# A change to a kernel

A Trainium2 kernel in Tile for eight cores. Each change is traced through the code before it is run; then its result is given, and at the end why.

## The inputs

From the reference program:

~~~python
D_MODEL = 1024
BATCH = 1
SEQ = 1024
DEPTH = 1
MEM_LEN = 256
HEAD_DIM = 64
NSA_HEADS = 16
NSA_KV_GROUPS = 4
NSA_HPG = NSA_HEADS // NSA_KV_GROUPS
CMP_LEN = 32
CMP_STRIDE = 16
CMP_HIDDEN = 256
SEL_BLOCK = 64
SEL_TOPK = 8
WINDOW = 512
Q_BLOCK = 128
ROPE_THETA = 500000.0
ROPE_DIM = HEAD_DIM // 4
RNN_WIDTH = D_MODEL
RNN_BLOCKS = 16
RNN_BLOCK_DIM = RNN_WIDTH // RNN_BLOCKS
CONV_WIDTH = 4
RGLRU_C = 8.0
XATTN_HEADS = 4
XATTN_WIDTH = XATTN_HEADS * HEAD_DIM
D_FF = 4 * D_MODEL
N_BRANCHES = 3
RMS_EPS = 1e-6
NSA_Q = NSA_HEADS * HEAD_DIM
NSA_KV = NSA_KV_GROUPS * HEAD_DIM
NSA_GATES = NSA_HEADS * 3
IN_WIDTHS = (NSA_Q, NSA_KV, NSA_KV, NSA_KV, NSA_KV, NSA_KV, NSA_KV, NSA_GATES,
             RNN_WIDTH, RNN_WIDTH, XATTN_WIDTH, N_BRANCHES * D_MODEL)
D_IN = sum(IN_WIDTHS)
kernel_name = "hybrid_nsa_rglru_gated_block"
~~~

The reference program's inputs, by name, type and shape, before any split over the cores:

~~~text
x: bfloat16 [1, 1024, 1024]
mem: bfloat16 [1, 256, 1024]
g_mix: bfloat16 [1, 1024]
w_in: bfloat16 [1, 1024, 7984]
cmp_pos_k: bfloat16 [1, 32, 64]
cmp_pos_v: bfloat16 [1, 32, 64]
w_cmp_k1: bfloat16 [1, 2048, 256]
w_cmp_k2: bfloat16 [1, 256, 64]
w_cmp_v1: bfloat16 [1, 2048, 256]
w_cmp_v2: bfloat16 [1, 256, 64]
conv_w: bfloat16 [1, 4, 1024]
conv_b: bfloat16 [1, 1024]
w_rg_a: bfloat16 [1, 16, 64, 64]
b_rg_a: bfloat16 [1, 1024]
w_rg_i: bfloat16 [1, 16, 64, 64]
b_rg_i: bfloat16 [1, 1024]
rg_lambda: bfloat16 [1, 1024]
g_mem: bfloat16 [1, 1024]
w_mem_kv: bfloat16 [1, 1024, 512]
w_xo: bfloat16 [1, 256, 1024]
w_o: bfloat16 [1, 1024, 1024]
g_mlp: bfloat16 [1, 1024]
w_up: bfloat16 [1, 1024, 4096]
w_down: bfloat16 [1, 4096, 1024]
g_final: bfloat16 [1024]
~~~

## The kernel

This version passes the check below. Parts that the changes do not touch are left out, as marked.

~~~python
import numpy as np
import ml_dtypes
from concourse import mybir, bass
D_MODEL, SEQ, HD = 1024, 1024, 64
BF, F32, F32R = mybir.dt.bfloat16, mybir.dt.float32, mybir.dt.float32r
ACT = mybir.ActivationFunctionType
ALU = mybir.AluOpType
AX = mybir.AxisListType
NEG = -1.0e30
EPS = 1e-6
OFF_KC, OFF_VC, OFF_KS, OFF_VS, OFF_KW, OFF_VW = 1024, 1280, 1536, 1792, 2048, 2304
OFF_G, OFF_XR, OFF_GR, OFF_QX, OFF_M = 2560, 2608, 3632, 4656, 4912
K = 1024
def input_shard_spec():
    ch = (None, ("core_a", "core_b", "hbm"))
    return {
        "conv_w": (None, None, ("core_a", "core_b", "hbm")),
        "conv_b": ch, "b_rg_a": ch, "b_rg_i": ch, "rg_lambda": ch,
        "w_rg_a": (None, ("core_a", "core_b", "hbm"), None, None),
        "w_rg_i": (None, ("core_a", "core_b", "hbm"), None, None),
    }
def make_tables():
    inv = 1.0 / (500000.0 ** (np.arange(0, 16, 2, dtype=np.float32) / np.float32(16)))
    def angles(pos):
        ang = pos.astype(np.float32)[:, None] * inv[None, :].astype(np.float32)
        return np.cos(ang).astype(np.float32), np.sin(ang).astype(np.float32)
    b = lambda a: a.astype(ml_dtypes.bfloat16)
    c, s = angles(np.arange(SEQ))
    rope = np.stack([np.concatenate([c, c], 1).T, np.concatenate([-s, s], 1).T]).astype(np.float32)
# ... lines 30 to 37 left out
    for h in range(2):
        tf[h, :, 0:128] = np.eye(128)
        tf[h, :63, 128:160] = np.concatenate([cc, cc, -cs, cs], 1)
        tf[h, :, 160:416] = (np.arange(16)[None, :] < np.arange(16)[:, None]).astype(np.float32).reshape(1, 256)
        for j in range(4):
            t = (2 * j + h) * 128 + q
            keys = 2 * j * 128 + np.arange(256)
            tb[h, :, j * 256:(j + 1) * 256] = np.where(keys[None, :] <= t[:, None], 0.0, NEG)
            n = np.arange(64)
            ok = (16 * n[None, :] + 31 <= t[:, None]) & (n[None, :] < 63)
            tb[h, :, 1536 + j * 64:1600 + j * 64] = np.where(ok, 0.0, NEG)
            if j >= 2:
                keys = (2 * j - 4) * 128 + np.arange(256)
                tb[h, :, 1024 + (j - 2) * 256:1280 + (j - 2) * 256] = np.where(keys[None, :] > t[:, None] - 512, 0.0, NEG)
                sblk = np.arange(16)
                cur = (t // 64)[:, None]
                forced = (sblk == 0)[None, :] | (sblk[None, :] == cur) | (sblk[None, :] == cur - 1)
                future = sblk[None, :] * 64 > t[:, None]
                o = 416 + (j - 2) * 32
                tf[h, :, o:o + 16] = np.where(forced | future, 0.0, 1.0)
                tf[h, :, o + 16:o + 32] = np.where(forced, 1e30, np.where(future, -1e30, 0.0))
            else:
                npad = np.maximum(511 - t, 0)
                tf[h, :, 480 + 2 * j] = np.where(npad > 0, 0.0, -NEG)
                tf[h, :, 481 + 2 * j] = npad
    hot = np.zeros((16, 1024), np.float32)
    for i in range(16):
        hot[i, i * 64:(i + 1) * 64] = 1.0
    return dict(rope=rope, rm=rm, tf=tf, tb=b(tb), hot=hot, idb=b(np.eye(128, dtype=np.float32)))
def kernel(tc, ins, outs):
    nc = tc.nc
    GROUPS = [list(range(8))]
# ... lines 70 to 73 left out
    V, S, PE, P = nc.vector, nc.scalar, nc.tensor, nc.gpsimd
    SP = nc.sync
    w_in = ins["w_in"][0].rearrange("(k p) f -> p k f", p=128)
    with tc.sbuf_pool(name="big", bufs=1) as big, tc.psum_pool(name="ps", bufs=2) as pp, tc.psum_pool(
            name="p1", bufs=1) as p1:
        def T(off, shape, dt, name):
            return big.tile(shape, dt, name=name, offset=int(off))
        def psA(dt=F32, shape=(128, 1024)):
            return pp.tile(list(shape), dt, name="psA", tag="A")
        def psB(dt=F32, shape=(128, 512)):
            return pp.tile(list(shape), dt, name="psB", tag="B")
        def psC(dt=F32, shape=(128, 512)):
            return p1.tile(list(shape), dt, name="psC", tag="C")
        def psO(dt=F32, shape=(128, 512)):
            return p1.tile(list(shape), dt, name="psO", tag="O")
        so = [int(186.75 * K)]
        def small(shape, dt, name):
            n = int(np.prod(shape[1:])) * (2 if dt == BF else 4)
            n = (n + 31) // 32 * 32
            t = T(so[0], shape, dt, name)
            so[0] += n
            assert so[0] <= 212480, (name, so[0])
            return t
        def half_tiles(ap):
            return ap.rearrange("p (j h t) -> p j h t", h=2, t=128)[:, :, bass.ds(hf, 1), :].rearrange("p j h t -> p (j h) t")
        x = ins["x"][0]
        xt = [T((64 + 2 * t) * K, [128, 1024], BF, f"x{t}") for t in range(8)]
        idb = small([128, 128], BF, "idb")
        gmix = small([128, 8], BF, "gmix")
        wcb = T(116 * K, [128, 8, 128], BF, "wcb")
# ... lines 104 to 106 left out
        SP.dma_start(out=xt[0][:], in_=x[0:128, :])
        S.dma_start(out=idb[:], in_=tab["idb"][:, :])
        S.dma_start(out=gmix[:], in_=ins["g_mix"][0].rearrange("(k p) -> p k", p=128))
        for t in range(1, 4):
# ... lines 111 to 121 left out
        CR = T(166.5 * K, [128, 1024], F32, "CR")
        SR = T(170.5 * K, [128, 1024], F32, "SR")
# ... lines 124 to 161 left out
        SP.dma_start(out=kts[64:80, :].bitcast(F32), in_=tab["hot"][:, :])
        memt = [T((182.75 + 2 * i) * K, [128, 1024], BF, f"mem{i}") for i in range(2)]
        for i in range(2):
            SP.dma_start(out=memt[i][:], in_=ins["mem"][0, i * 128:(i + 1) * 128, :])
        gmem = small([128, 8], BF, "gmem")
        SP.dma_start(out=gmem[:], in_=ins["g_mem"][0].rearrange("(k p) -> p k", p=128))
# ... lines 168 to 178 left out
        def rsqrt_mean(out, ss, n):
            V.tensor_scalar(out=ss, in0=ss, scalar1=1.0 / 1024.0, scalar2=EPS, op0=ALU.mult, op1=ALU.add)
            P.tensor_tensor(out=out, in0=ss, in1=expo[:, 0:n], op=ALU.pow)
# ... lines 182 to 186 left out
        def stats(h):
            r = rstd[:, 4 * h:4 * h + 4]
            rsqrt_mean(r, ssq[:, 4 * h:4 * h + 4], 4)
            V.tensor_tensor(out=diag[:, 4 * h:4 * h + 4, :], in0=idf.unsqueeze(1).to_broadcast([128, 4, 128]),
                            in1=r.unsqueeze(2).to_broadcast([128, 4, 128]), op=ALU.mult)
            pr = psC()
            PE.matmul(pr[:], onesr[:], diag[:, 4 * h:4 * h + 4, :], start=True, stop=True)
            S.copy(rbc[:, h * 512:(h + 1) * 512], pr[:])
        for t in range(8):
            S.activation(junk[:], xt[t][:], ACT.Square, accum_out=ssq[:, t:t + 1])
            pt = psB(BF, (128, 8, 128))
            for k in range(8):
                PE.transpose(pt[:, k, :], xt[t][:, k * 128:(k + 1) * 128], idb[:])
            dst = xgb[:, :, t * 128:(t + 1) * 128]
            V.tensor_tensor(out=xg32[:, :, t * 128:(t + 1) * 128], in0=pt[:],
# ... lines 202 to 213 left out
        V.tensor_scalar(out=rown[:], in0=rstd[:].rearrange("p (j h) -> p j h", h=2)[:, :, bass.ds(hf, 1)].rearrange("p j h -> p (j h)"),
                        scalar1=0.5, scalar2=None, op0=ALU.mult)
        def proj(w, c0, rhs):
            ps = psA()
            for i in range(2):
                for k in range(8):
                    PE.matmul(ps[:, i * 512:(i + 1) * 512], w[:, k, c0:c0 + 128], rhs(k, i), start=(k == 0), stop=(k == 7))
            return ps
        seq = lambda k, i: xg32[:, k, i * 512:(i + 1) * 512]
        P.tensor_tensor(out=CR[:], in0=CR[:], in1=rbc[:], op=ALU.mult)
        P.tensor_tensor(out=SR[:], in0=SR[:], in1=rbc[:], op=ALU.mult)
# ... lines 225 to 233 left out
        QT = T(154 * K, [128, 4, 512], F32R, "QT")
# ... lines 235 to 238 left out
        pq = psA()
        v4 = lambda ap: ap.rearrange("p (j t) -> p j t", j=4)
        for c in range(2):
            for k in range(8):
# ... lines 243 to 277 left out
        V.tensor_scalar(out=lam[:, 3:4], in0=prf[:, 7:8], scalar1=-1.0, scalar2=0.0, op0=ALU.mult, op1=ALU.max)
        V.tensor_tensor(out=lam[:, 2:3], in0=lam[:, 2:3], in1=lam[:, 3:4], op=ALU.add)
        V.tensor_scalar(out=lam[:, 4:5], in0=lam[:, 2:3], scalar1=-4.0, scalar2=None, op0=ALU.mult)
        V.tensor_scalar(out=lam[:, 5:6], in0=lam[:, 2:3], scalar1=4.0, scalar2=None, op0=ALU.mult)
        hb = small([128, 2], F32, "hb")
        V.tensor_scalar(out=hb[:], in0=prf[:, 5:7], scalar1=0.5, scalar2=None, op0=ALU.mult)
        mss = small([128, 2], F32, "mss")
        mrs = small([128, 2], F32, "mrs")
        xm = small([128, 4], F32, "xm")
        xs = small([128, 4], F32, "xs")
        vv_ = T(152 * K, [128, 8, 128], BF, "vv_")
        def values(half):
            ps = psB(F32, (128, 4, 128))
            for tt in range(4):
                t = half * 4 + tt
                for k in range(8):
                    PE.matmul(ps[:, tt, :], xgb[:, k, t * 128:(t + 1) * 128], wv[:, k, :], start=(k == 0), stop=(k == 7))
            V.tensor_tensor(out=vv_[:, half * 4:half * 4 + 4, :], in0=ps[:],
                            in1=rstd[:, half * 4:half * 4 + 4].unsqueeze(2).to_broadcast([128, 4, 128]), op=ALU.mult)
        values(0)
        SG = T(162 * K, [128, 4, 268], F32, "SG")
# ... lines 299 to 303 left out
        V.tensor_scalar(out=SG[:], in0=SG[:], scalar1=0.5, scalar2=0.5, op0=ALU.mult, op1=ALU.add)
        kcT = small([64, 64], F32R, "kcT")
        vcb = small([64, 64], BF, "vcb")
        def fill_compress():
# ... lines 308 to 328 left out
                P.tensor_tensor(out=klo[0:64, g], in0=kcvf[0:64, h], in1=khi[0:64, g], op=ALU.subtract)
                yield 1.7
            hid = T(126 * K, [128, 2, 2, 66], F32, "hid")
            zz = lambda r, a, st, sp: PE.matmul(a, zr[r, 0:128], zr[r, 0:132].rearrange("p (a b) -> p a b", a=2), start=st, stop=sp)
            for i in (1, 0):
                ph = psB(F32, (128, 2, 66))
                rows = slice(i * 64, (i + 1) * 64)
                zz(rows, ph[:], True, False)
                n = 0
                for l in range(32):
                    for c in range(2):
                        for src in ((khi, klo) if i == 0 else (khi,)):
                            if l < 16:
                                rhs, dst = src[rows, bass.ds(l, 64, step=16)], ph[:, c, 0:64]
                            else:
                                rhs, dst = src[rows, bass.ds(16 + l, 64, step=16)], ph[:, c, 1:65]
                            PE.matmul(dst, w1[rows, l, c * 128:(c + 1) * 128], rhs, start=False, stop=False)
                            n += 1
                            if n in (32, 64, 96):
                                yield 1.3
                zz(rows, ph[:], False, True)
                V.tensor_copy(hid[:, i], ph[:])
            V.tensor_tensor(out=bia[:], in0=hid[:, :, :, 0], in1=hid[:, :, :, 64], op=ALU.add)
            hh = T(132 * K + 2112, [128, 2, 2, 64], F32, "hh")
            for i in range(2):
                V.tensor_tensor(out=hh[:, i], in0=hid[:, i, :, 1:65], in1=bia[:, i].unsqueeze(2).to_broadcast([128, 2, 64]),
                                op=ALU.add)
            h2 = T(126 * K, [128, 2, 2, 64], F32, "h2")
            V.tensor_tensor(out=h2[:], in0=hh[:], in1=hh[:], op=ALU.mult)
            V.tensor_scalar(out=h2[:], in0=h2[:], scalar1=0.044715, scalar2=1.0, op0=ALU.mult, op1=ALU.add)
            V.tensor_tensor(out=h2[:], in0=h2[:], in1=hh[:], op=ALU.mult)
            yield 0.5
            S.activation(h2[:], h2[:], ACT.Tanh, scale=0.7978845608028654)
            V.tensor_scalar(out=h2[:], in0=h2[:], scalar1=1.0, scalar2=0.5, op0=ALU.add, op1=ALU.mult)
            hidr = T(94784, [128, 2, 2, 64], F32R, "hidr")
            V.tensor_tensor(out=hidr[:], in0=h2[:], in1=hh[:], op=ALU.mult)
            yield 0.5
            pk = psB(F32, (128, 2, 64))
            for i in range(2):
# ... lines 368 to 380 left out
        RF = lambda i, nm: T(64 * K + 4160 * i, [128, 1028], F32, nm)
        RB = lambda i, nm: T(64 * K + 24960 + 2080 * i, [128, 1024], BF, nm)
        def fill_rnn():
            def proj_rnn(i, dst, o=0):
                for hlf in range(2):
                    ps = psB()
                    for k in range(8):
                        PE.matmul(ps[:], wrnn[i][:, k, :], xgb[:, k, hlf * 512:(hlf + 1) * 512], start=(k == 0), stop=(k == 7))
                    V.tensor_tensor(out=dst[:, o + hlf * 512:o + hlf * 512 + 512], in0=ps[:], in1=rbc[:, hlf * 512:hlf * 512 + 512],
                                    op=ALU.mult)
                    yield 1.7
            xr = RF(0, "xr")
            P.memset(xr[:, 0:3], 0.0)
            yield from proj_rnn(0, xr, 3)
            xc = RF(1, "xc")
            P.tensor_scalar(out=xc[:, 0:1024], in0=xr[:, 0:1024], scalar1=prf[:, 0:1], scalar2=prf[:, 4:5], op0=ALU.mult, op1=ALU.add)
            gr = RF(3, "gr")
            yield from proj_rnn(1, gr)
            th1 = RF(4, "th1")
            yield from proj_rnn(2, th1)
            for t in range(1, 4):
                V.scalar_tensor_tensor(out=xc[:, 0:1024], in0=xr[:, t:t + 1024], scalar=prf[:, t:t + 1], in1=xc[:, 0:1024],
                                       op0=ALU.mult, op1=ALU.add)
                yield 0.6
            xcb = RB(0, "xcb")
            P.tensor_copy(xcb[:], xc[:, 0:1024])
            g2 = RF(5, "g2")
            S.activation(g2[:, 0:1024], gr[:, 0:1024], ACT.Square)
            P.tensor_scalar(out=g2[:, 0:1024], in0=g2[:, 0:1024], scalar1=0.044715, scalar2=1.0, op0=ALU.mult, op1=ALU.add)
            P.tensor_tensor(out=g2[:, 0:1024], in0=g2[:, 0:1024], in1=gr[:, 0:1024], op=ALU.mult)
            yield 0.6
            th1b = T(122 * K, [128, 1024], BF, "th1b")
            S.activation(th1b[:], th1[:, 0:1024], ACT.Tanh, scale=0.5)
            yield 0.6
            S.activation(g2[:, 0:1024], g2[:, 0:1024], ACT.Tanh, scale=0.7978845608028654)
            ggb = T(120 * K, [128, 1024], BF, "ggb")
            V.scalar_tensor_tensor(out=ggb[:], in0=g2[:, 0:1024], scalar=1.0, in1=gr[:, 0:1024], op0=ALU.add, op1=ALU.mult)
            yield 0.6
            thr, thi = RF(2, "thr"), RF(3, "thi")
            for i, dst in enumerate((thr, thi)):
                for hlf in range(2):
                    ps = psB()
                    PE.matmul(ps[:], wbd[:, i, :], xcb[:, hlf * 512:(hlf + 1) * 512], start=True, stop=True)
# ... lines 424 to 432 left out
            m2 = RF(5, "m2")
            S.activation(m2[:, 0:1024], aa[:, 0:1024], ACT.Square)
            V.scalar_tensor_tensor(out=m2[:, 0:1024], in0=m2[:, 0:1024], scalar=1.0, in1=tl[:, 0:1024], op0=ALU.add, op1=ALU.mult)
            yield 0.6
            S.activation(m2[:, 0:1024], m2[:, 0:1024], ACT.Sqrt)
            yield 0.6
            V.scalar_tensor_tensor(out=m2[:, 0:1024], in0=m2[:, 0:1024], scalar=0.5, in1=xc[:, 0:1024], op0=ALU.mult, op1=ALU.mult)
            yield 0.6
            hs = RF(2, "hs")
            V.tensor_tensor_scan(out=hs[:, 0:1024], data0=aa[:, 0:1024], data1=m2[:, 0:1024], initial=0.0, op0=ALU.mult, op1=ALU.add)
            yield 1.0
            V.scalar_tensor_tensor(out=hs[:, 0:1024], in0=hs[:, 0:1024], scalar=0.25, in1=ggb[:], op0=ALU.mult, op1=ALU.mult)
            yield 0.6
            ysr = T(184.75 * K, [128, 1024], BF, "ysr")
            V.scalar_tensor_tensor(out=ysr[:], in0=th1b[:], scalar=1.0, in1=hs[:, 0:1024], op0=ALU.add, op1=ALU.mult)
            box_["ysr"] = ysr
            yield 0.6
        def fill_x():
            uT = box_["uT"]
            memT = T(132 * K, [128, 8, 256], BF, "memT")
            for i in range(2):
                S.activation(T(108 * K, [128, 1024], BF, f"mjunk{i}")[:], memt[i][:], ACT.Square, accum_out=mss[:, i:i + 1])
            rsqrt_mean(mrs[:], mss[:], 2)
            for i in range(2):
                memn = T((108 if i == 0 else 106) * K, [128, 1024], BF, f"memn{i}")
                P.tensor_scalar(out=memn[:], in0=memt[i][:], scalar1=mrs[:, i:i + 1], scalar2=None, op0=ALU.mult)
                yield 0.2
                pm = psB(BF, (128, 1024))
                for k in range(8):
                    PE.transpose(pm[:, k * 128:(k + 1) * 128], memn[:, k * 128:(k + 1) * 128], idb[:])
                V.tensor_tensor(out=memT[:, :, i * 128:(i + 1) * 128], in0=pm[:].rearrange("p (a b) -> p a b", a=8),
                                in1=gmem[:].unsqueeze(2).to_broadcast([128, 8, 128]), op=ALU.mult)
                yield 0.8
            kxT = T(96 * K, [128, 2, 256], F32R, "kxT")
            vx = T(98 * K, [128, 2, 256], BF, "vx")
            qxr = T(99 * K, [128, 256], F32, "qxr")
            qxT = T(100 * K, [128, 2, 128], F32R, "qxT")
            pq = psB()
            for k in range(8):
                PE.matmul(pq[:, 0:256], uT[:, k, :], wqx[:, k, :], start=(k == 0), stop=(k == 7))
            S.mul(qxr[:], pq[:, 0:256], 0.125)
            yield 1.0
            pk = psB()
            for c in range(2):
                for k in range(8):
                    PE.matmul(pk[:, c * 256:(c + 1) * 256], wmem[:, k, c * 128:(c + 1) * 128], memT[:, k, :],
                              start=(k == 0), stop=(k == 7))
            S.copy(kxT[:], pk[:].rearrange("p (a b) -> p a b", a=2))
            yield 1.8
            pq = psB()
            for c in range(2):
                PE.transpose(pq[:, c * 128:(c + 1) * 128], qxr[:, c * 128:(c + 1) * 128], idf)
            S.copy(qxT[:], pq[:, 0:256].rearrange("p (a b) -> p a b", a=2))
            pk = psB()
            for m in range(2):
                for k in range(8):
                    PE.matmul(pk[:, m * 256:(m + 1) * 256], memT[:, k, m * 128:(m + 1) * 128], wmem[:, k, 256:512],
                              start=(k == 0), stop=(k == 7))
            S.copy(vx[:], pk[:].rearrange("p (a b) -> p a b", a=2))
            yield 1.8
            HORD = (0, 2, 1, 3)
            pxs = T(101 * K, [128, 4, 256], BF, "pxs")
            for hp in range(2):
                px = psB(F32, (128, 2, 256))
                for i in range(2):
                    hx = HORD[2 * hp + i]
                    r = slice((hx % 2) * 64, (hx % 2) * 64 + 64)
                    PE.matmul(px[:, i, :], qxT[r, hx // 2, :], kxT[r, hx // 2, :], start=True, stop=True)
                V.tensor_reduce(out=xm[:, 2 * hp:2 * hp + 2], in_=px[:], axis=AX.X, op=ALU.max, negate=True)
                for i in range(2):
                    ii = 2 * hp + i
                    S.activation(pxs[:, ii, :], px[:, i, :], ACT.Exp, bias=xm[:, ii:ii + 1], accum_out=xs[:, ii:ii + 1])
                yield 0.8
            V.reciprocal(xs[:], xs[:])
            th2 = T(106 * K, [128, 8, 128], BF, "th2")
            for g in range(2):
                pg = psB(F32, (128, 4, 128))
                for c in range(4):
                    for k in range(8):
                        PE.matmul(pg[:, c, :], wm2[:, k, (4 * g + c) * 128:(4 * g + c + 1) * 128], uT[:, k, :], start=(k == 0), stop=(k == 7))
                S.activation(th2[:, 4 * g:4 * g + 4, :], pg[:], ACT.Tanh, scale=0.5)
                yield 1.7
            P.tensor_scalar(out=th2[:], in0=th2[:], scalar1=0.5, scalar2=0.5, op0=ALU.mult, op1=ALU.add)
            pT = psB(BF, (128, 8, 128))
            for i in range(4):
                for m in range(2):
                    PE.transpose(pT[:, i * 2 + m, :], pxs[:, i, m * 128:(m + 1) * 128], idb[:])
            pxT = T(103 * K, [128, 8, 128], BF, "pxT")
            V.tensor_copy(pxT[:], pT[:])
            yield 0.7
            po = psB()
            ox = T(105 * K, [128, 4, 64], BF, "ox")
            for i, hx in enumerate(HORD):
                for m in range(2):
                    PE.matmul(po[:, i * 64:(i + 1) * 64], pxT[:, i * 2 + m, :], vx[:, m, hx * 64:(hx + 1) * 64],
                              start=(m == 0), stop=(m == 1))
            V.tensor_tensor(out=ox[:].rearrange("p (a b) c -> p b a c", a=2), in0=po[:, 0:256].rearrange("p (b a c) -> p b a c", a=2, b=2),
                            in1=xs[:].rearrange("p (b a) -> p b a", a=2).unsqueeze(3).to_broadcast([128, 2, 2, 64]), op=ALU.mult)
            yield 0.5
            pT = psB(BF, (128, 2, 128))
            for c in range(2):
                PE.transpose(pT[:, c, :], ox[:, 2 * c:2 * c + 2, :].rearrange("p a b -> p (a b)"), idb[:])
            oxT = T(105.5 * K, [128, 2, 128], BF, "oxT")
            V.tensor_copy(oxT[:], pT[:])
            yield 0.5
            ygx = T(182.75 * K, [128, 8, 128], BF, "ygx")
            box_["ygx"] = ygx
            for g in range(2):
                py = psB(F32, (128, 4, 128))
                for c in range(4):
                    for k in range(2):
                        PE.matmul(py[:, c, :], wxo[:, k, (4 * g + c) * 128:(4 * g + c + 1) * 128], oxT[:, k, :], start=(k == 0), stop=(k == 1))
                V.tensor_tensor(out=ygx[:, 4 * g:4 * g + 4, :], in0=py[:], in1=th2[:, 4 * g:4 * g + 4, :], op=ALU.mult)
                yield 0.6
        box_ = {}
        own = pid * 128
        ysn = T(178.5 * K, [128, 4, 2, 256], BF, "ysn")
        Pb = [T((166.5 + 2 * i) * K, [128, 1024], BF, f"pb{i}") for i in range(3)]
        PTb = [T((172.5 + 2 * i) * K, [128, 8, 128], BF, f"ptb{i}") for i in range(3)]
        two = lambda shape, dt, name: [small(shape, dt, name + str(i)) for i in range(2)]
        ec = small([128, 4, 64], F32, "ec")
        pcb = small([128, 4, 64], BF, "pcb")
        pcT = small([64, 512], BF, "pcT")
        accs = [small([128, 4, 64], F32, f"acc{i}") for i in range(4)]
        tmpo = two([128, 4, 64], F32, "tmpo")
        yb = small([128, 256], BF, "yb")
        sts = [small([128, 16], F32, f"st{i}") for i in range(4)]
# ... lines 560 to 566 left out
        def qtile(j, h, kr):
            return QT[0:kr, h, j * 128:(j + 1) * 128]
        def branch(j, win):
            kt0 = 2 if (win and j == 3) else 0
            nk = 2 * (j + 1) - kt0
            keys = nk * 128
            hpt = max(1, 1024 // keys) if keys in (256, 512) else 1
            KT, kr = (ktw, 64) if win else (kts, 80 if j >= 2 else 64)
            st = sts[cnt["b"] % 4]
            cnt["b"] += 1
            masks = [(keys - 256, tb[:, j * 256:(j + 1) * 256])]
            if win and j >= 2:
                masks.append((0, tb[:, 1024 + (j - 2) * 256:1280 + (j - 2) * 256]))
            box = {}
            units = []
            for h0 in range(0, 4, hpt):
                u = cnt["u"]
# ... lines 584 to 586 left out
                def s_stage(h0=h0, pb=pb, d=d):
                    ps = d["ps"] = psA()
                    for hi in range(hpt):
                        base = hi * keys
                        for c0 in range(0, keys, 512):
                            n = min(512, keys - c0)
                            mk = [(o, a) for o, a in masks if c0 <= o < c0 + n]
                            PE.matmul(ps[:, base + c0:base + c0 + n], qtile(j, h0 + hi, kr),
                                      KT[0:kr, kt0 * 128 + c0:kt0 * 128 + c0 + n], start=True, stop=not mk)
                            for i, (o, a) in enumerate(mk):
                                PE.matmul(ps[:, base + o:base + o + 256], idb[:], a, start=False, stop=(i == len(mk) - 1))
                    V.tensor_reduce(out=st[:, h0:h0 + hpt],
                                    in_=ps[:, 0:hpt * keys].rearrange("p (a b) -> p a b", a=hpt), axis=AX.X, op=ALU.max, negate=True)
                    if win and j < 2:
                        V.tensor_scalar(out=st[:, h0:h0 + hpt], in0=st[:, h0:h0 + hpt], scalar1=tf[:, 480 + 2 * j:481 + 2 * j],
                                        scalar2=None, op0=ALU.min)
                        V.tensor_scalar(out=st[:, 12 + h0:12 + h0 + hpt], in0=st[:, h0:h0 + hpt], scalar1=0.0, scalar2=None, op0=ALU.min)
                def e_stage(h0=h0, pb=pb, d=d):
                    ps = d["ps"]
                    for hi in range(hpt):
                        S.activation(pb[:, hi * keys:(hi + 1) * keys], ps[:, hi * keys:(hi + 1) * keys], ACT.Exp,
                                     bias=st[:, h0 + hi:h0 + hi + 1], accum_out=st[:, 4 + h0 + hi:5 + h0 + hi])
                    if win and j < 2:
                        S.activation(st[:, 8 + h0:8 + h0 + hpt], st[:, 12 + h0:12 + h0 + hpt], ACT.Exp)
                def t_stage(h0=h0, pb=pb, ptb=ptb, u=u):
                    n = hpt * nk
                    pt = psC(BF, (128, 8, 128))
                    for i in range(n):
                        PE.transpose(pt[:, i, :], pb[:, i * 128:(i + 1) * 128], idb[:])
                    if u % 2:
                        S.copy(ptb[:, 0:n, :], pt[:, 0:n, :])
                    else:
                        V.tensor_copy(ptb[:, 0:n, :], pt[:, 0:n, :])
                def v_stage(h0=h0, ptb=ptb):
                    if h0 == 0:
                        box["po"] = psO(F32, (128, 4, 64))
                    po = box["po"]
                    vo = 64 if win else 0
                    for hi in range(hpt):
                        for p in range(nk):
                            PE.matmul(po[:, h0 + hi, :], ptb[:, hi * nk + p, :], vv_[:, kt0 + p, vo:vo + 64], start=(p == 0),
                                      stop=(p == nk - 1))
                def c_stage(h0=h0):
                    if h0 + hpt == 4:
                        po = box["po"]
                        sums = st[:, 4:8]
                        if win and j < 2:
                            V.scalar_tensor_tensor(out=sums, in0=st[:, 8:12], scalar=tf[:, 481 + 2 * j:482 + 2 * j], in1=sums,
                                                   op0=ALU.mult, op1=ALU.add)
                        V.tensor_scalar(out=sums, in0=sums, scalar1=1e-30, scalar2=None, op0=ALU.max)
                        V.reciprocal(sums, sums)
                        V.tensor_tensor(out=sums, in0=sums, in1=SG[:, j, bass.ds(2 if win else 1, 4, step=3)], op=ALU.mult)
                        if win:
                            to = accs[j]
                        else:
                            to = tmpo[j % 2]
                        V.tensor_tensor(out=to[:], in0=po[:], in1=sums.unsqueeze(2).to_broadcast([128, 4, 64]), op=ALU.mult)
                        if not win:
                            P.tensor_tensor(out=accs[j][:], in0=accs[j][:], in1=to[:], op=ALU.add)
                units.append([s_stage, e_stage, t_stage, v_stage, c_stage])
            return units
        def compressed(j):
            st = cst[j % 2]
            sb = sbs[j % 2]
            d = {}
            def s_stage():
                ps = d["ps"] = psB(F32, (128, 4, 64))
                PE.matmul(ps[:], idb[:], tb[:, 1536 + j * 64:1600 + j * 64].unsqueeze(1).to_broadcast([128, 4, 64]), start=True,
                          stop=False)
                for hd in range(4):
                    PE.matmul(ps[:, hd, :], qtile(j, hd, 64), kcT[:, :], start=False, stop=(hd == 3))
                V.tensor_reduce(out=st[:, 0:4], in_=ps[:], axis=AX.X, op=ALU.max, negate=True)
                if j == 0:
                    V.tensor_scalar(out=st[:, 0:4], in0=st[:, 0:4], scalar1=1e20, scalar2=None, op0=ALU.min)
            def e_stage():
                ps = d["ps"]
                for hd in range(4):
                    S.activation(ec[:, hd, :], ps[:, hd, :], ACT.Exp, bias=st[:, hd:hd + 1])
                V.scalar_tensor_tensor(out=ec[:], in0=ec[:], scalar=1.17549435e-38, in1=ec[:], op0=ALU.is_ge, op1=ALU.mult)
                V.tensor_reduce(out=st[:, 4:8], in_=ec[:], axis=AX.X, op=ALU.add)
                V.tensor_scalar(out=st[:, 4:8], in0=st[:, 4:8], scalar1=1e-30, scalar2=None, op0=ALU.max)
                V.reciprocal(st[:, 4:8], st[:, 4:8])
                V.tensor_tensor(out=ec[:], in0=ec[:], in1=st[:, 4:8].unsqueeze(2).to_broadcast([128, 4, 64]), op=ALU.mult)
                P.tensor_copy(pcb[:], ec[:])
                if j >= 2:
                    V.tensor_reduce(out=imp[:], in_=ec[:].rearrange("p a b -> p b a"), axis=AX.X, op=ALU.add)
                    V.tensor_reduce(out=vv[:], in_=imp[:].rearrange("p (a b) -> p a b", b=4), axis=AX.X, op=ALU.add)
                    V.scalar_tensor_tensor(out=vv[:], in0=imp[:, bass.ds(3, 16, step=4)], scalar=-0.5, in1=vv[:], op0=ALU.mult,
                                           op1=ALU.add)
                    V.scalar_tensor_tensor(out=vv[:, 1:16], in0=imp[:, bass.ds(3, 15, step=4)], scalar=0.5, in1=vv[:, 1:16],
                                           op0=ALU.mult, op1=ALU.add)
                    o = 416 + (j - 2) * 32
                    V.tensor_tensor(out=vv[:], in0=vv[:], in1=tf[:, o:o + 16], op=ALU.mult)
                    V.tensor_tensor(out=vv[:], in0=vv[:], in1=tf[:, o + 16:o + 32], op=ALU.add)
                    o_ = vv[:].unsqueeze(1).to_broadcast([128, 16, 16])
                    s_ = vv[:].unsqueeze(2).to_broadcast([128, 16, 16])
                    V.tensor_tensor(out=gt[:], in0=o_, in1=s_, op=ALU.is_gt)
                    V.tensor_tensor(out=eq[:], in0=o_, in1=s_, op=ALU.is_equal)
                    V.tensor_tensor(out=eq[:], in0=eq[:], in1=lt, op=ALU.mult)
                    V.tensor_tensor(out=gt[:], in0=gt[:], in1=eq[:], op=ALU.add)
                    V.tensor_reduce(out=sb[:], in_=gt[:], axis=AX.X, op=ALU.add)
                    V.tensor_scalar(out=sb[:], in0=sb[:], scalar1=7.5, scalar2=NEG, op0=ALU.is_ge, op1=ALU.mult)
            def t_stage():
                pT = psC(BF, (128, 512))
                for hd in range(4):
                    PE.transpose(pT[0:64, hd * 128:(hd + 1) * 128], pcb[:, hd, :], idb[:])
                V.tensor_copy(pcT[:], pT[0:64, :])
            def sel_stage():
                if j >= 2:
                    pT = psC()
                    PE.transpose(pT[0:16, 0:128], sb[:], idf)
                    V.tensor_copy(QT[64:80, :, j * 128:(j + 1) * 128], pT[0:16, 0:128].unsqueeze(1).to_broadcast([16, 4, 128]))
            def v_stage():
                po = psB(F32, (128, 4, 64))
                for hd in range(4):
                    PE.matmul(po[:, hd, :], pcT[:, hd * 128:(hd + 1) * 128], vcb[:], start=True, stop=True)
                to = tmpo[j % 2]
                V.tensor_tensor(out=to[:], in0=po[:],
                                in1=SG[:, j, bass.ds(0, 4, step=3)].unsqueeze(2).to_broadcast([128, 4, 64]), op=ALU.mult)
                P.tensor_tensor(out=accs[j][:], in0=accs[j][:], in1=to[:], op=ALU.add)
            return [[s_stage, e_stage, t_stage, v_stage, sel_stage]]
        def finish(j):
            def f():
                V.tensor_tensor(out=yb[:], in0=accs[j][:].rearrange("p a b -> p (a b)"), in1=SG[:, j, 12:268], op=ALU.mult)
                pT = psC(BF, (128, 2, 128))
                for c in range(2):
                    PE.transpose(pT[:, c, :], yb[:, c * 128:(c + 1) * 128], idb[:])
                V.tensor_copy(ysn[:, j], pT[:].rearrange("p a b -> p (a b)").unsqueeze(1).to_broadcast([128, 2, 256]))
            return f
        units = []
        for j in range(4):
            units += branch(j, True)
        nwin = len(units)
        sel = [branch(j, False) for j in range(4)]
        sel[1][1].append(finish(0))
        sel[2][1].append(finish(1))
        sel[2][3].append(finish(2))
        sel[3][3].append(finish(3))
        none = [[lambda: None]]
        units += (sel[0] + sel[1] + compressed(2) + none + compressed(3) + none + compressed(0) + sel[2][:1]
                  + compressed(1) + sel[2][1:] + sel[3])
        sel[1][1].pop()
        sel[2][1].append(finish(0))
        sel[2][1].pop(-2)
        sel[2][2].append(finish(1))
        n = len(units)
        ET = mybir.EngineType
        gens = dict(c=fill_compress(), r=fill_rnn(), x=fill_x())
        script = ["c"] * 9 + ["r", "c"] * 8 + ["r"] + ["x", "r"] * 40
        pos = [0]
        def filler():
            while pos[0] < len(script):
                v = next(gens[script[pos[0]]], None)
                pos[0] += 1
                if v is not None:
                    return v
            return None
        with tc.manual_schedule(engines={ET.PE, ET.DVE, ET.Activation, ET.Pool}):
            for i in range(n + 5):
                for st_, lag in ((4, 4), (0, 0), (2, 2), (1, 0), (3, 3), (5, 5)):
                    if 0 <= i - lag < n and len(units[i - lag]) > st_:
                        units[i - lag][st_]()
                budget = 1.3
                while budget > 0:
                    v = filler()
                    if v is None:
                        break
                    budget -= v
            while filler() is not None:
                pass
        ysr, ygx = box_["ysr"], box_["ygx"]
        wup = ins["w_up"][0].rearrange("(k p) f -> p k f", p=128)
        wdn = ins["w_down"][0].rearrange("(f p) d -> p f d", p=128)
        wo = T(128 * K, [128, 8, 1024], BF, "wo")
        wu = [T(8 * K * k, [128, 4096], BF, f"wu{k}") for k in range(8)]
        wd = [T(64 * K + 8 * K * f, [128, 4, 1024], BF, f"wd{f}") for f in range(8)]
        for k in range(6):
            SP.dma_start(out=wu[k][:], in_=wup[:, k, :])
        for k in range(0, 8, 4):
            SP.dma_start(out=wo[:, k:k + 4, :], in_=ins["w_o"][0].rearrange("(k p) f -> p k f", p=128)[:, k:k + 4, :])
        for k in range(6, 8):
            SP.dma_start(out=wu[k][:], in_=wup[:, k, :])
        for f in range(8):
            SP.dma_start(out=wd[f][:], in_=wdn[:, 4 * f:4 * f + 4, :])
        rcr = T(170.5 * K, [128, 8, 128], BF, "rcr")
        rcn = T(172.5 * K, [128, 8, 256], BF, "rcn")
        with tc.collective(replica_groups=GROUPS, shared_outs=[rcr[:], rcn[:]], sems=2) as co:
            a, b = co.sems
            n1 = co.remote_dma_broadcast_einops(rcr[:], ysr[:].rearrange("p (s c) -> p s c", s=8), remote_sem=a,
                                                rearrange="R p S c -> S p R c")
            n2 = co.remote_dma_broadcast_einops(rcn[:], ysn[:].rearrange("p j e c -> p (j e) c"), remote_sem=b,
                                                rearrange="R p S c -> S p R c")
            co.wait_inc(a, n1, acquire=[rcr[:]])
            co.wait_inc(b, n2, acquire=[rcn[:]])
        xo = T(146 * K, [128, 1024], BF, "xo")
        nc.sync.dma_start(out=xo[:], in_=x[bass.ds(own, 128), :])
        yT = T(144 * K, [128, 4, 2, 128], BF, "yT")
        V.tensor_tensor(out=yT[:].rearrange("p a b c -> p (a b) c"), in0=rcr[:], in1=ygx[:], op=ALU.add)
        V.tensor_tensor(out=yT[:], in0=rcn[:].rearrange("p (g e) (b c) -> p g e b c", e=2, b=2)[:, :, bass.ds(hf, 1)].rearrange(
            "p g e b c -> p g (e b) c"), in1=yT[:], op=ALU.add)
# ... lines 787 to 792 left out
        V.tensor_tensor(out=hres[:], in0=ph[:], in1=xo[:], op=ALU.add)
        ss2 = small([128, 2], F32, "ss2")
        rs2 = small([128, 2], F32, "rs2")
        vrow = T(152 * K, [128, 1024], BF, "vrow")
        S.activation(vrow[:], hres[:], ACT.Square, accum_out=ss2[:, 0:1])
        rsqrt_mean(rs2[:, 0:1], ss2[:, 0:1], 1)
        V.tensor_scalar(out=vrow[:], in0=hres[:], scalar1=rs2[:, 0:1], scalar2=None, op0=ALU.mult)
        pT = psB(BF, (128, 8, 128))
        for k in range(8):
            PE.transpose(pT[:, k, :], vrow[:, k * 128:(k + 1) * 128], idb[:])
        vT = T(154 * K, [128, 8, 128], BF, "vT")
        V.tensor_tensor(out=vT[:], in0=pT[:], in1=gmlp[:].unsqueeze(2).to_broadcast([128, 8, 128]), op=ALU.mult)
# ... lines 805 to 822 left out
        V.tensor_tensor(out=hres[:], in0=pd[:], in1=hres[:], op=ALU.add)
        S.activation(vrow[:], hres[:], ACT.Square, accum_out=ss2[:, 1:2])
        rsqrt_mean(rs2[:, 1:2], ss2[:, 1:2], 1)
        ob = T(158 * K, [128, 1024], BF, "ob")
        V.scalar_tensor_tensor(out=ob[:], in0=hres[:], scalar=rs2[:, 1:2], in1=gfb[:], op0=ALU.mult, op1=ALU.mult)
# ... lines 828 to 834 left out
~~~

## The check

Each version is built for the chip and then run in the instruction-level simulator with its race detector on. The run must end, and the outputs must be finite and agree with the reference within bounds. A version can fail by a data race, a semaphore race, a deadlock, NaN or inf, wrong values, a read of memory that it has not written, or a refusal by the build. The simulator fills memory that was never written with NaN and refuses most reads of bytes that still belong to an earlier tile. Tile gives a tile its slot at its first write; tiles of one tag take their slots in the order in which the code first writes them, while other ready work may be reordered; a deadlock over slots is found when the kernel is built. The race detector takes semaphore waits and drains, with what follows from them, as order. Queue order serves between TensorE's matmuls and transposes, except in the row-tile case below; on another engine it does not order a compute instruction's write after an earlier compute instruction's read, whatever the distance. It also counts as data races, when nothing orders them, two engines on one PSUM bank and 32-partition quadrant, reads included; two matmuls from different row tiles of one tiling mode into one bank and quadrant; and two Pool instructions in which different Q7 cores both read or both write the same 16 partitions, the cores being counted from each operand's start partition. A wait on an engine's compute instruction covers its earlier compute instructions. Most reads of SBUF or PSUM bytes last written under another tensor's name are refused, padding included.

## Change 1, to the kernel above

~~~diff
--- before.py
+++ after.py
@@ -345,7 +345,7 @@
                             PE.matmul(dst, w1[rows, l, c * 128:(c + 1) * 128], rhs, start=False, stop=False)
                             n += 1
                             if n in (32, 64, 96):
-                                yield 1.3
+                                yield 1.0
                 zz(rows, ph[:], False, True)
                 V.tensor_copy(hid[:, i], ph[:])
             V.tensor_tensor(out=bia[:], in0=hid[:, :, :, 0], in1=hid[:, :, :, 64], op=ALU.add)
@@ -401,7 +401,7 @@
             for t in range(1, 4):
                 V.scalar_tensor_tensor(out=xc[:, 0:1024], in0=xr[:, t:t + 1024], scalar=prf[:, t:t + 1], in1=xc[:, 0:1024],
                                        op0=ALU.mult, op1=ALU.add)
-                yield 0.6
+                yield 1.3
             xcb = RB(0, "xcb")
             P.tensor_copy(xcb[:], xc[:, 0:1024])
             g2 = RF(5, "g2")
@@ -449,24 +449,24 @@
             yield 0.6
         def fill_x():
             uT = box_["uT"]
-            memT = T(132 * K, [128, 8, 256], BF, "memT")
+            memT = T(178.5 * K, [128, 8, 256], BF, "memT")
             for i in range(2):
-                S.activation(T(108 * K, [128, 1024], BF, f"mjunk{i}")[:], memt[i][:], ACT.Square, accum_out=mss[:, i:i + 1])
+                S.activation(T(77 * K, [128, 1024], BF, f"mjunk{i}")[:], memt[i][:], ACT.Square, accum_out=mss[:, i:i + 1])
             rsqrt_mean(mrs[:], mss[:], 2)
+            yield 0.3
             for i in range(2):
-                memn = T((108 if i == 0 else 106) * K, [128, 1024], BF, f"memn{i}")
-                P.tensor_scalar(out=memn[:], in0=memt[i][:], scalar1=mrs[:, i:i + 1], scalar2=None, op0=ALU.mult)
-                yield 0.2
+                V.tensor_scalar(out=memt[i][:], in0=memt[i][:], scalar1=mrs[:, i:i + 1], scalar2=None, op0=ALU.mult)
+                yield 0.3
                 pm = psB(BF, (128, 1024))
                 for k in range(8):
-                    PE.transpose(pm[:, k * 128:(k + 1) * 128], memn[:, k * 128:(k + 1) * 128], idb[:])
+                    PE.transpose(pm[:, k * 128:(k + 1) * 128], memt[i][:, k * 128:(k + 1) * 128], idb[:])
                 V.tensor_tensor(out=memT[:, :, i * 128:(i + 1) * 128], in0=pm[:].rearrange("p (a b) -> p a b", a=8),
                                 in1=gmem[:].unsqueeze(2).to_broadcast([128, 8, 128]), op=ALU.mult)
-                yield 0.8
-            kxT = T(96 * K, [128, 2, 256], F32R, "kxT")
-            vx = T(98 * K, [128, 2, 256], BF, "vx")
-            qxr = T(99 * K, [128, 256], F32, "qxr")
-            qxT = T(100 * K, [128, 2, 128], F32R, "qxT")
+                yield 1.0
+            kxT = T(24 * K, [128, 2, 256], F32R, "kxT")
+            vx = T(26 * K, [128, 2, 256], BF, "vx")
+            qxr = T(27 * K, [128, 256], F32, "qxr")
+            qxT = T(28 * K, [128, 2, 128], F32R, "qxT")
             pq = psB()
             for k in range(8):
                 PE.matmul(pq[:, 0:256], uT[:, k, :], wqx[:, k, :], start=(k == 0), stop=(k == 7))
@@ -491,7 +491,7 @@
             S.copy(vx[:], pk[:].rearrange("p (a b) -> p a b", a=2))
             yield 1.8
             HORD = (0, 2, 1, 3)
-            pxs = T(101 * K, [128, 4, 256], BF, "pxs")
+            pxs = T(29 * K, [128, 4, 256], BF, "pxs")
             for hp in range(2):
                 px = psB(F32, (128, 2, 256))
                 for i in range(2):
@@ -504,7 +504,7 @@
                     S.activation(pxs[:, ii, :], px[:, i, :], ACT.Exp, bias=xm[:, ii:ii + 1], accum_out=xs[:, ii:ii + 1])
                 yield 0.8
             V.reciprocal(xs[:], xs[:])
-            th2 = T(106 * K, [128, 8, 128], BF, "th2")
+            th2 = T(20 * K, [128, 8, 128], BF, "th2")
             for g in range(2):
                 pg = psB(F32, (128, 4, 128))
                 for c in range(4):
@@ -517,11 +517,11 @@
             for i in range(4):
                 for m in range(2):
                     PE.transpose(pT[:, i * 2 + m, :], pxs[:, i, m * 128:(m + 1) * 128], idb[:])
-            pxT = T(103 * K, [128, 8, 128], BF, "pxT")
+            pxT = T(22 * K, [128, 8, 128], BF, "pxT")
             V.tensor_copy(pxT[:], pT[:])
             yield 0.7
             po = psB()
-            ox = T(105 * K, [128, 4, 64], BF, "ox")
+            ox = T(31 * K, [128, 4, 64], BF, "ox")
             for i, hx in enumerate(HORD):
                 for m in range(2):
                     PE.matmul(po[:, i * 64:(i + 1) * 64], pxT[:, i * 2 + m, :], vx[:, m, hx * 64:(hx + 1) * 64],
@@ -532,7 +532,7 @@
             pT = psB(BF, (128, 2, 128))
             for c in range(2):
                 PE.transpose(pT[:, c, :], ox[:, 2 * c:2 * c + 2, :].rearrange("p a b -> p (a b)"), idb[:])
-            oxT = T(105.5 * K, [128, 2, 128], BF, "oxT")
+            oxT = T(31.5 * K, [128, 2, 128], BF, "oxT")
             V.tensor_copy(oxT[:], pT[:])
             yield 0.5
             ygx = T(182.75 * K, [128, 8, 128], BF, "ygx")
@@ -667,7 +667,7 @@
                 V.tensor_scalar(out=st[:, 4:8], in0=st[:, 4:8], scalar1=1e-30, scalar2=None, op0=ALU.max)
                 V.reciprocal(st[:, 4:8], st[:, 4:8])
                 V.tensor_tensor(out=ec[:], in0=ec[:], in1=st[:, 4:8].unsqueeze(2).to_broadcast([128, 4, 64]), op=ALU.mult)
-                P.tensor_copy(pcb[:], ec[:])
+                V.tensor_copy(pcb[:], ec[:])
                 if j >= 2:
                     V.tensor_reduce(out=imp[:], in_=ec[:].rearrange("p a b -> p b a"), axis=AX.X, op=ALU.add)
                     V.tensor_reduce(out=vv[:], in_=imp[:].rearrange("p (a b) -> p a b", b=4), axis=AX.X, op=ALU.add)
@@ -718,21 +718,18 @@
             units += branch(j, True)
         nwin = len(units)
         sel = [branch(j, False) for j in range(4)]
-        sel[1][1].append(finish(0))
+        win = units
+        sel[2][0].append(finish(0))
         sel[2][1].append(finish(1))
         sel[2][3].append(finish(2))
         sel[3][3].append(finish(3))
-        none = [[lambda: None]]
-        units += (sel[0] + sel[1] + compressed(2) + none + compressed(3) + none + compressed(0) + sel[2][:1]
-                  + compressed(1) + sel[2][1:] + sel[3])
-        sel[1][1].pop()
-        sel[2][1].append(finish(0))
-        sel[2][1].pop(-2)
-        sel[2][2].append(finish(1))
+        w3 = win[7:11]
+        units = (win[:7] + sel[0] + sel[1] + compressed(2) + w3[:1] + compressed(3) + w3[1:2] + compressed(0) + w3[2:3]
+                 + compressed(1) + w3[3:] + sel[2] + sel[3])
         n = len(units)
         ET = mybir.EngineType
         gens = dict(c=fill_compress(), r=fill_rnn(), x=fill_x())
-        script = ["c"] * 9 + ["r", "c"] * 8 + ["r"] + ["x", "r"] * 40
+        script = ["c"] * 3 + ["x", "c", "c"] * 6 + ["r", "x"] * 40
         pos = [0]
         def filler():
             while pos[0] < len(script):
@@ -760,11 +757,11 @@
         wo = T(128 * K, [128, 8, 1024], BF, "wo")
         wu = [T(8 * K * k, [128, 4096], BF, f"wu{k}") for k in range(8)]
         wd = [T(64 * K + 8 * K * f, [128, 4, 1024], BF, f"wd{f}") for f in range(8)]
-        for k in range(6):
+        for k in (0, 1, 4, 5):
             SP.dma_start(out=wu[k][:], in_=wup[:, k, :])
         for k in range(0, 8, 4):
             SP.dma_start(out=wo[:, k:k + 4, :], in_=ins["w_o"][0].rearrange("(k p) f -> p k f", p=128)[:, k:k + 4, :])
-        for k in range(6, 8):
+        for k in (2, 3, 6, 7):
             SP.dma_start(out=wu[k][:], in_=wup[:, k, :])
         for f in range(8):
             SP.dma_start(out=wd[f][:], in_=wdn[:, 4 * f:4 * f + 4, :])
~~~

### Trace

1. The diff, hunk by hunk.
- fill_compress: three yields go from 1.3 to 1.0 (filler pacing only).
- fill_rnn: the convolution yields go from 0.6 to 1.3.
- fill_x: memT moves to 178.5K and mjunk to 77K. memn is gone; memt is scaled in place on VectorE. kxT, vx, qxr, qxT, pxs, th2, pxT, ox and oxT move into 20K to 32K.
- compressed: the pcb copy goes from Pool to VectorE.
- Unit order: win[7:11] is spread among the compressed units, the `none` fillers go, and the finish(j) hooks move.
- script: x starts after three c steps, and r comes after the c steps.
- Loads: wu2 and wu3 are issued after wo.

2. Yields only change how much filler goes between stages. With `budget = 1.3`, a 1.0 step admits one more step in its iteration. No operand changes, so correctness depends on which stage needs which filler result; that is taken up in step 9.

3. memT is 8·256·2 = 4096 bytes, 178.5K to 182.5K, exactly the bytes of ysn (4·2·256·2 = 4096). Is ysn first written, by finish(0), before memT's last read? finish(0) is at index 5 of sel[2][0], so its time depends on the unit list. win0 has 1 unit (256 keys, hpt 4), win1 has 2, win2 has 4 and win3 has 4. The new list is: win0-2 at 0-6, sel0 at 7, sel1 at 8-9, compressed(2) at 10, w3[0] at 11, compressed(3) at 12, w3[1] at 13, compressed(0) at 14, w3[2] at 15, compressed(1) at 16, w3[3] at 17, sel2 at 18-21, sel3 at 22-25; n = 26. finish(0) runs at i = 18+5 = 23. memT's last read, the vx matmuls, is in the eighth x step: six x steps are inside `["x", "c", "c"] * 6`, and the next two follow after two r steps. The script holds 3+18 entries before that, then four more. Even at one entry per iteration the 25th entry comes at i = 24, but steps of 0.3 and 0.5 share iterations, so it is normally well before 23. The margin is plausible; the exact c costs are left out.

4. mjunk at 77K covers 78848 to 80896. RF(3) is 64K + 12480 = 78016 to 82128, used by gr and thi. The first x step precedes the first r step in the script, so mjunk's accesses come before gr's first write, and Tile orders the overlap. xt6 and xt7 held those bytes, and their readers are in the `for t in range(8)` loop before the manual schedule. This closes on the code order.

5. memt[i] in place: `V.tensor_scalar(out=memt[i][:], in0=memt[i][:], ...)`. Input and output coincide exactly rather than partly overlapping. The Trainium skill's warning about 2x_2P concerns partial overlap, so element for element it is sound. The scalar mrs is SBUF fp32 [128,1], legal on VectorE. The ACT Square read and the transposes are ordered by Tile's dependencies. ygx at 182.75K and ysr at 184.75K reuse memt later, and memt's last reads are the early transposes.

6. The block at 20K to 32K: th2 20-22K, pxT 22-24K, kxT 24-26K, vx 26-27K, qxr 27-28K, qxT 28-29K, pxs 29-31K, ox 31-31.5K, oxT 31.5-32K. These sizes tile without overlap. wu2 (16-24K) and wu3 (24-32K) are written after the schedule, so their loads follow the readers. The earlier owner of 20-32K is in left-out lines. `uT = box_["uT"]` is now evaluated at the fourth script entry; its writer is left out too, and nothing is concluded from that.

7. The pcb copy on VectorE reads ec (fp32) and writes bf16 in SBUF, legal there; the transposes wait for it as before.

8. The unit order: who writes accs[j] first? In branch's c_stage, `if win: to = accs[j]` followed by `V.tensor_tensor(out=to[:], in0=po[:], ...)` is a plain write, reached only `if h0 + hpt == 4`. Other branches add: `P.tensor_tensor(out=accs[j][:], in0=accs[j][:], in1=to[:], op=ALU.add)` in compressed's v_stage and in the selected c_stage. So the window's last unit must come first for each j.
- j=0: win0 c_stage at i = 0+4 = 4; sel0 adds at 11, compressed(0) at 14+3 = 17; finish at 23. In order.
- j=1: win1 ends at unit 2, c_stage at 6; sel1 adds at 9+4 = 13, compressed(1) at 19; finish at 24. In order.
- j=2: win2 ends at unit 6, c_stage at 10; compressed(2) adds at 10+3 = 13; sel2 at 25; finish at 26. In order.
- j=3: hpt is 1 for 768 keys, so only w3[3], unit 17, reaches the write, at i = 21. compressed(3) is unit 12, and its v_stage runs at i = 12+3 = 15.
Thus at i = 15 Pool reads accs[3], six trips before its first plain write. Before the change win3 ended at unit 10, c_stage at i = 14, ahead of every compressed unit.

9. Could something printed fill accs[3] earlier? `accs = [small([128, 4, 64], F32, f"acc{i}") for i in range(4)]` only allocates; `small` advances its own offset for each tile, so no other printed tile lies there. The add itself is the only access before i = 21. Tile orders accesses as the code issues them, and the schedule is manual for Pool and DVE, so the add is not moved behind the window write. At i = 21 that write would also overwrite the compressed sum for j=3, so even zeroed bytes would lose that branch.
The other new orderings: compressed(2) reads kcT at i = 10, earlier than the old unit 14. The number of c steps is partly left out, so that is a risk of the same kind but unproven. The sel masks for j=2 and j=3 are written at i = 14 and 16, before sel2's s_stage at 18.

10. Weighing: the accs[3] read at i = 15 is certain on every schedule and reads bytes never written. The kcT timing and the uT key are possible only. The NaN filling would spread from that read, but the read itself is met first; lost values are a later consequence. The forecast is a refused read of unwritten memory.

Verdict before the run: it reads memory that it has not written, or goes out of bounds (chance of passing: 4 in 100).

### Result

The version read memory that it had not written, or went out of bounds.

~~~text
concourse.bass_interp.WorkerFailure: Worker process crashed during simulation: 1 (exit code 1), 2 (exit code 1), 3 (exit code 1), 4 (exit code 1), 5 (exit code 1), 6 (exit code 1), 7 (exit code 1), 8 (exit code 1)
Worker 1 raised RuntimeError: Attempt to read data for sbuf tensor acc3_518 (id: 93) accessed memory that's uninitialized
(The other workers' errors are in this exception's `raised`, and on stderr.)
~~~

## Trying a fix

Step 8 found this: `acc3` in the message is `accs[3]`, read by the add in the `v_stage` of `compressed(3)` at i = 15, before `w3[3]` writes it at i = 21. The new `units` order set it off. The first contribution must store and the window must add; this keeps the interleaving.

~~~diff
--- before.py
+++ after.py
@@ -637,10 +637,10 @@
                         V.reciprocal(sums, sums)
                         V.tensor_tensor(out=sums, in0=sums, in1=SG[:, j, bass.ds(2 if win else 1, 4, step=3)], op=ALU.mult)
-                        if win:
+                        if win and j < 3:
                             to = accs[j]
                         else:
                             to = tmpo[j % 2]
                         V.tensor_tensor(out=to[:], in0=po[:], in1=sums.unsqueeze(2).to_broadcast([128, 4, 64]), op=ALU.mult)
-                        if not win:
+                        if not win or j == 3:
                             P.tensor_tensor(out=accs[j][:], in0=accs[j][:], in1=to[:], op=ALU.add)
                 units.append([s_stage, e_stage, t_stage, v_stage, c_stage])
@@ -701,8 +701,9 @@
                 for hd in range(4):
                     PE.matmul(po[:, hd, :], pcT[:, hd * 128:(hd + 1) * 128], vcb[:], start=True, stop=True)
-                to = tmpo[j % 2]
+                to = accs[j] if j == 3 else tmpo[j % 2]
                 V.tensor_tensor(out=to[:], in0=po[:],
                                 in1=SG[:, j, bass.ds(0, 4, step=3)].unsqueeze(2).to_broadcast([128, 4, 64]), op=ALU.mult)
-                P.tensor_tensor(out=accs[j][:], in0=accs[j][:], in1=to[:], op=ALU.add)
+                if j < 3:
+                    P.tensor_tensor(out=accs[j][:], in0=accs[j][:], in1=to[:], op=ALU.add)
             return [[s_stage, e_stage, t_stage, v_stage, sel_stage]]
         def finish(j):
~~~

For j = 3 the compressed result is stored at i = 15, the window is added at 21, the selected branch at 29, and `finish(3)` reads at 30. The window now passes through `tmpo[1]`, whose reuse Tile orders; no space is added. The shared `sts[3]` is free before `sel[3]` starts at 22. The build already succeeded, so `uT` existed. What remains is the placement of the moved tiles against left-out owners, which the first fault may have hidden. Chance of passing: 77 in 100.

The patched version passed the check.

The pass confirms the cause: in the simulator (the patched version was not run on a chip) `accs[3]` is stored at i = 15, the window adds at 21 and the selected branch at 29. This cures the fault with the interleaving kept. It gives up the direct window store for j = 3, which now goes through `tmpo[1]` and a Pool add. The two halves of the patch were not tested apart.

## Why change 1 failed

The rule is the check's: no read of memory that was not written, so the plain writer of an accumulator has to come before its adds. `to = accs[j]` is reached in the unit with `h0 + hpt == 4`, which for j = 3 is the last of four.

The same lines stand in the passing kernel. There win3 fills units 7 to 10, so its write comes at i = 14, and `compressed(3)`, at unit 16, adds at i = 19.

A chip would be harmed too (not run): the overwrite at i = 21 discards the compressed sum for j = 3, whatever the bytes held.

The trace in hindsight. Step 1 miscounts: the diff changes one `yield` line in fill_compress, which runs five times (n reaches 64 for i = 1 and 128 for i = 0), not three yields; nothing rested on that count. Step 8 decided it, and its unit positions and lags hold on recounting. Step 9 correctly adds that the late write would lose the compressed sum. Step 3's ysn margin and step 9's kcT timing rest partly on left-out `fill_compress` lines, and step 6's `uT` key on an unprinted writer. The failing run reached simulation, so its build had found the `uT` key; it stops at acc3, but the patched version keeps those orders, so in that simulator run they raised no error.

To carry over. When units that share an accumulator are reordered, compute for each index which stage makes the plain first write and at which trip, lag included, and check that every add comes later.
